# A change to a kernel

A Trainium2 kernel in Tile. Each change is traced through the code before it is run; then its result is given, and at the end why.

## The inputs

From the reference program:

~~~python
D_MODEL = 2048
BATCH = 1
SEQ = 256
DEPTH = 1
DEC_BATCH = 8
DEC_SEQ = 4
PAST_LEN = 2048
PAGE_SIZE = 128
D_MIX = D_MODEL
RWKV_WIDTH = D_MIX // 4
RWKV_HEAD = 64
RWKV_HEADS = RWKV_WIDTH // RWKV_HEAD
DECAY_LORA = 64
ICLR_LORA = 64
GATE_LORA = 128
RWKV_PROJ = 3 * RWKV_WIDTH + DECAY_LORA + ICLR_LORA + GATE_LORA
RWKV_SPLITS = (RWKV_WIDTH, 2 * RWKV_WIDTH, 3 * RWKV_WIDTH, 3 * RWKV_WIDTH + DECAY_LORA, 3 * RWKV_WIDTH + DECAY_LORA + ICLR_LORA)
GN_EPS = 64e-5
LRU_WIDTH = D_MIX // 4
LRU_BLOCKS = 8
LRU_BLOCK = LRU_WIDTH // LRU_BLOCKS
CONV_W = 4
RG_C = 8.0
ATTN_WIDTH = D_MIX - RWKV_WIDTH - LRU_WIDTH
ATTN_HEAD = 128
ATTN_HEADS = ATTN_WIDTH // ATTN_HEAD
DIL_PAIRS = ((128, 1), (512, 4), (2048, 16))
ATTN_WINDOW = 2048
N_BUCKETS = 32
REL_MAX_DIST = ATTN_WINDOW
N_IN = RWKV_PROJ + 2 * LRU_WIDTH + 3 * ATTN_WIDTH
D_FF = 4 * D_MODEL
RMS_EPS = 1e-6
NEG = -1e30
kernel_name = 'hybrid_rwkv7_rglru_dilated_attn_step'
~~~

The reference program's inputs, by name, type and shape:

~~~text
x_prompt: float32 [1, 256, 2048]
x_sample: float32 [8, 4, 2048]
state_rwkv_wkv: float32 [1, 8, 8, 64, 64]
state_rwkv_shift: float32 [1, 8, 1792]
state_lru_h: float32 [1, 8, 512]
state_lru_conv: float32 [1, 8, 3, 512]
cache_attn_k: float32 [1, 8, 2048, 8, 128]
cache_attn_v: float32 [1, 8, 2048, 8, 128]
rel_bias: float32 [32, 8]
norm_mix_pre: float32 [1, 2048]
norm_mix_post: float32 [1, 2048]
norm_ffn_pre: float32 [1, 2048]
norm_ffn_post: float32 [1, 2048]
w_in: float32 [1, 2048, 5888]
w_out: float32 [1, 2048, 2048]
rwkv_mu: float32 [1, 1792]
rwkv_w0: float32 [1, 512]
rwkv_w_up: float32 [1, 64, 512]
rwkv_a0: float32 [1, 512]
rwkv_a_up: float32 [1, 64, 512]
rwkv_g_up: float32 [1, 128, 512]
rwkv_k_k: float32 [1, 512]
rwkv_k_a: float32 [1, 512]
rwkv_r_k: float32 [1, 8, 64]
rwkv_lnx_g: float32 [1, 512]
rwkv_lnx_b: float32 [1, 512]
lru_conv_w: float32 [1, 4, 512]
lru_conv_b: float32 [1, 512]
lru_wa: float32 [1, 8, 64, 64]
lru_ba: float32 [1, 512]
lru_wx: float32 [1, 8, 64, 64]
lru_bx: float32 [1, 512]
lru_lambda: float32 [1, 512]
ffn_w1: float32 [1, 2048, 8192]
ffn_w2: float32 [1, 8192, 2048]
~~~

## The kernel

This version passes the check below. Parts that the changes do not touch are left out, as marked.

~~~python
import math
from contextlib import ExitStack
import numpy as np
import concourse.bass as bass
import concourse.tile as tile
from concourse import mybir
F32 = mybir.dt.float32
F32R = mybir.dt.float32r
AF = mybir.ActivationFunctionType
ALU = mybir.AluOpType
PSUM = bass.MemoryType.PSUM
D = 2048
NP_, NS = 256, 32
NT = NP_ + NS
NB = 8
# ... lines 16 to 21 left out
NEG = -1e30
SCALE = 128 ** -0.5
CDEC = math.exp(-0.5)
NKC = 896
NKEY = NKC + NS
# ... lines 27 to 39 left out
assert sorted(sum((k for _, k in PASSES), [])) == list(range(16))
RW, RH = 4, 3
PRIO = {"gen_sample_scores": 0, "gen_sample_pv": 0, "gen_prompt_pv": 0.5}
# ... lines 43 to 45 left out
NSTR, LAG = 2, 3
GATE = 'Q1'
POS = np.concatenate([np.array([p for p in range(1536) if p % 16 < 4]), np.arange(1536, 2048)])
PV = {}
_o = 0
for _n, _w in (("gpre", 16), ("gpost", 16), ("fpre", 16), ("fpost", 16), ("mu", 14), ("w0", 4), ("a0", 4),
               ("kk", 4), ("ka", 4), ("rk", 4), ("lnxg", 4), ("lnxb", 4), ("convw", 16), ("convb", 4),
               ("ba", 4), ("bx", 4), ("lam", 4), ("h0", 32), ("shift", 112), ("conv", 96)):
# ... lines 54 to 56 left out
CA = {}
_o = 0
for _n, _w in (("ident", 128), ("ones", 128), ("blk", 128), ("maskb", 8), ("sel", 32)):
    CA[_n] = (_o, _w)
    _o += _w
NCA = _o
# ... lines 63 to 67 left out
NCB = _o
def _bucket(d):
    d = np.asarray(d)
    dd = np.maximum(d, 1).astype(np.float32)
    large = 16 + (np.log(dd / np.float32(16)) / np.float32(math.log(128.0)) * np.float32(16)).astype(np.int32)
    return np.where(d < 16, d, np.minimum(large, 31))
def _lnn(d):
# ... lines 75 to 77 left out
    return np.where(n > 0, np.log(np.maximum(n, 1).astype(np.float64)), NEG).astype(np.float32)
def _consts():
    p = np.arange(128)
    ca = np.zeros((128, NCA), np.float32)
    def put(dst, tab, name, a):
        o, w = tab[name]
        dst[:, o:o + w] = a.reshape(128, w)
    put(ca, CA, "ident", np.eye(128))
    put(ca, CA, "ones", np.ones((128, 128)))
    put(ca, CA, "blk", (p[:, None] // 64 == p[None, :] // 64).astype(np.float32))
    put(ca, CA, "maskb", (p[:, None] % 8 == np.arange(8)[None]).astype(np.float32))
    sel = np.zeros((128, 32), np.float32)
    for e in range(2):
        sel[64 * e + 32:64 * e + 64] = np.eye(32)
    put(ca, CA, "sel", sel)
    cb = np.zeros((128, NCB), np.float32)
    s = p[:, None] % 64
    t = np.arange(64)[None]
    mm = np.concatenate([s < t, s <= t], axis=1).astype(np.float32)
    put(cb, CB, "matmask", mm)
    lv = []
    for m in (16, 32):
        lv.append((s // (2 * m) == t // (2 * m)) & (s % (2 * m) < m) & (t % (2 * m) >= m))
    put(cb, CB, "lvl", np.concatenate(lv, axis=1).astype(np.float32))
    put(cb, CB, "i64", (s == t).astype(np.float32))
# ... lines 103 to 105 left out
    put(cb, CB, "smask", np.concatenate([same & (r // 8 < c // 8), same & (r // 8 <= c // 8)], axis=1).astype(np.float32))
    dd = np.arange(384) - 128
    dv = np.maximum(dd, 0)
    oh_p = np.zeros((32, 384), np.float32)
    oh_p[_bucket(dv), np.arange(384)] = 1.0
    ln_p = np.broadcast_to(_lnn(dd)[None], (8, 384)).copy()
    oh_s = np.zeros((4, 32, NKEY), np.float32)
    ln_s = np.full((4, 8, NKEY), NEG, np.float32)
    for tq in range(4):
        dist = 2048 + tq - POS
        oh_s[tq, _bucket(dist), np.arange(NKC)] = 1.0
        ln_s[tq, :, :NKC] = _lnn(dist)[None]
        for tk in range(4):
            for b in range(8):
                col = NKC + tk * 8 + b
                d = tq - tk
                oh_s[tq, _bucket(max(d, 0)), col] = 1.0
                if d >= 0:
                    ln_s[tq, b, col] = _lnn(np.array([d]))[0]
# ... lines 125 to 131 stand in the diff
    "o_wkv_s": (128, 4, NB, 64),
    "o_shift_p": (128, 14),
    "o_shift_s": (128, 14, NB),
    "o_h_p": (128, 4),
    "o_h_s": (128, 4, NB),
    "o_conv_p": (128, 4, 3),
    "o_conv_s": (128, 4, 24),
    "o_k": (128, 8, NT),
    "o_v": (128, 8, NT),
}
def prepare(inputs):
# ... lines 143 to 146 left out
    x = np.concatenate([g["x_prompt"][0], xs], axis=0)
# ... lines 148 to 151 left out
    a["w_out"] = np.concatenate([wo[ks].reshape(len(ks), 128, -1, 8 // len(ks), 128).transpose(2, 1, 3, 0, 4).reshape(-1, 128, 1024)
                                 for _, ks in PASSES])
    a["w1"] = g["ffn_w1"][0].reshape(2, 8, 128, 64, 128).transpose(3, 0, 2, 1, 4).reshape(64, 2, 128, 1024)
    a["w2"] = g["ffn_w2"][0].reshape(NBLK, 2, 8, 128, 16, 128).transpose(0, 4, 1, 3, 2, 5).reshape(NBLK, 16, 2, 128, 1024)
    cols = {
# ... lines 157 to 165 left out
        "h0": g["state_lru_h"][0].reshape(NB, 4, 128).transpose(2, 1, 0).reshape(128, 32),
        "shift": g["state_rwkv_shift"][0].reshape(NB, 14, 128).transpose(2, 1, 0).reshape(128, 112),
        "conv": g["state_lru_conv"][0].reshape(NB, 3, 4, 128).transpose(3, 2, 1, 0).reshape(128, 96),
    }
    pv = np.zeros((128, NPV), np.float32)
# ... lines 171 to 173 left out
    a["lora"] = np.concatenate([
        np.concatenate([g["rwkv_w_up"][0], g["rwkv_a_up"][0]], axis=0), g["rwkv_g_up"][0]], axis=1)
    gates = np.zeros((128, 2, 4, 128), np.float32)
    for i, nm in enumerate(("lru_wa", "lru_wx")):
        for n in range(8):
            e = n % 2
            gates[64 * e:64 * e + 64, i, n // 2, 64 * e:64 * e + 64] = g[nm][0, n]
    a["gates"] = gates
    st = g["state_rwkv_wkv"][0].reshape(NB, 4, 2, 64, 64)
    a["wkv0"] = st.transpose(2, 4, 1, 0, 3).reshape(128, 4, NB, 64)
    kc = g["cache_attn_k"][0][:, POS]
    a["kc"] = kc.reshape(NB, 2, 448, 2, 4, 128).transpose(3, 0, 1, 5, 4, 2)
    vc = g["cache_attn_v"][0][:, POS]
    a["vc"] = vc.reshape(NB, 7, 128, 2, 4, 128).transpose(3, 0, 2, 1, 4, 5)
    rb = g["rel_bias"]
    a["rb"] = rb
    rx = np.zeros((4, 32, 2, 4, 4, 8), np.float32)
# ... lines 191 to 197 stand in the diff
    def samp(v):
        return np.ascontiguousarray(v.reshape(4, 8, *v.shape[1:]).swapaxes(0, 1))
    def vec(v):
        return v.transpose(*range(2, v.ndim), 1, 0).reshape(*v.shape[2:], -1)
    def st(v):
        v = v.reshape(2, 64, 4, -1, 64).transpose(3, 2, 0, 4, 1)
        return np.ascontiguousarray(v.reshape(v.shape[0], 8, 64, 64))[None]
    k = r["o_k"].transpose(2, 1, 0)
    v = r["o_v"].transpose(2, 1, 0)
    c = np.ascontiguousarray
# ... lines 208 to 217 left out
class Arena:
    def __init__(self, tiles):
        self.tiles = tiles
        self.free = [[(0, t.shape[1])] for t in tiles]
        self.live = {}
    def get(self, *dims, order=None, top=False):
# ... lines 224 to 227 left out
        for i in order:
            fits = [j for j, (o, w) in enumerate(self.free[i]) if w >= n]
# ... lines 230 to 248 left out
    def put(self, *aps):
        for ap in aps:
            i, o, n, _ = self.live.pop(id(ap))
            fr = sorted(self.free[i] + [(o, n)])
            out = []
            for o2, n2 in fr:
                if out and out[-1][0] + out[-1][1] == o2:
                    out[-1] = (out[-1][0], out[-1][1] + n2)
                else:
                    out.append((o2, n2))
            self.free[i] = out
class Banks:
# ... lines 261 to 263 left out
    def get(self):
        return self.b.pop(0) if self.b else None
    def put(self, *bs):
        self.b.extend(bs)
def build(tc, A, O):
    nc = tc.nc
    sy, dv, ac, po, pe = nc.sync, nc.vector, nc.scalar, nc.gpsimd, nc.tensor
    with ExitStack() as ctx:
# ... lines 272 to 276 left out
        dp = pool("dram", 1, space=bass.MemoryType.DRAM)
        ca = cp.tile([128, NCA], F32, name="ca")
# ... lines 279 to 291 left out
        ident = ca[:, CA["ident"][0]:][:, :128]
        ones = ca[:, CA["ones"][0]:][:, :128]
        blk = ca[:, CA["blk"][0]:][:, :128]
        maskb = ca[:, CA["maskb"][0]:][:, :8]
        sel = ca[:, CA["sel"][0]:][:, :32]
        def pvc(name, i=0, n=1):
            o, _ = PV[name]
            return pv[:, o + i:o + i + n]
        bt = psb.tile([128, 5, 512], F32, name="bt")
        banks = Banks(bt, 5)
# ... lines 302 to 305 left out
        arena = Arena([arx, ar1])
        facc = arm.rearrange("p (k t) -> p k t", k=KT)
        streams = [arm[:, 0:2304], arm[:, 2304:4608]] + [arena.get(2048, top=True) for _ in range(NSTR)]
        strx = streams[2:]
# ... lines 310 to 318 left out
        chunks += [A["w_in"][m, h] for m, h in in_seq]
        chunks += [A["w_out"][i] for i in range(32)]
        ffn_seq = []
        for j in range(NBLK):
            s1 = order_phase(16, 2, n1) if j == 0 else order_phase(16, 2, 0)
            ffn_seq.append(s1)
            if j == 0:
                halves |= set(range(len(chunks) + n1 - 1, len(chunks) + 2 * n1))
            chunks += [A["w1"][16 * j + m, h] for m, h in s1]
            chunks += [A["w2"][j, m, h] for m in range(16) for h in range(2)]
        st = {"dma": 0, "split": 0, "use": 0, "done": 0}
        w32, whi, wlo = {}, {}, {}
        def ensure_dma(n):
            while st["dma"] < min(n, len(chunks), st["split"] + RW):
                i = st["dma"]
                w32[i] = wp.tile([128, 8, 128], F32, name="w32", tag="w32")
                sy.dma_start(out=w32[i], in_=chunks[i].rearrange("p (k c) -> p k c", c=128))
                st["dma"] += 1
        def ensure_split(n):
            while st["split"] < min(n, len(chunks), st["done"] + RH):
                i = st["split"]
                ensure_dma(i + 1)
                t = w32.pop(i)
                h, l = ring_h[:, i % RH], ring_l[:, i % RH]
                for lo, hi in ((0, 4), (4, 8)) if i in halves else ((0, 8),):
                    ac.activation(out=h[:, lo:hi], in_=t[:, lo:hi], func=AF.Copy)
                    dv.tensor_tensor(out=l[:, lo:hi], in0=t[:, lo:hi], in1=h[:, lo:hi].bitcast(F32), op=ALU.subtract)
# ... lines 346 to 354 left out
        def sum_cols(ps, extra, srcs):
            pe.matmul(out=ps[:, 0:3], lhsT=ident, rhs=extra, start=True, stop=False)
            for j, src in enumerate(srcs):
                for i, lo, n in TOK:
                    pe.matmul(out=ps[:, i:i + 1], lhsT=src[:, lo:lo + n], rhs=ones[:, 0:1],
                              start=False, stop=(j == len(srcs) - 1 and i == 2))
        def spread_cols(ps, cols):
            for i, lo, n in ((0, 0, 128), (1, 128, 128), (2, 256, 32)):
                pe.matmul(out=ps[:, lo:lo + n], lhsT=cols[:, i:i + 1].to_broadcast([128, 128]),
                          rhs=ident[:, 128 - n:128], start=True, stop=True)
        def warm(n, lhsT, rhs):
            b = banks.get()
            for _ in range(n):
# ... lines 368 to 385 left out
        def take():
            while cred[0] < 1:
                yield 0
            cred[0] -= 1
# ... lines 390 to 405 left out
        def run_phase(seq, lead, half, X, evac, budget, before2=None):
# ... lines 407 to 409 left out
            while i < len(seq):
# ... lines 411 to 416 left out
                cis = [advance() for _ in grp]
                for mm, _ in grp:
# ... lines 419 to 429 left out
                for mm, hf in grp:
                    if hf == half - 1:
                        evac(mm, tiles.pop(mm))
                i += len(grp)
        po.memset(eps[:, 0:1], RMS_EPS)
        po.memset(eps[:, 1:2], GN_EPS)
        po.memset(rc[:, 9:12], float(D * RMS_EPS))
        po.memset(rs_a, 0.0)
        warm(10, rs_a[:, 0:128], rs_a[:, 128:256])
        ac.activation(out=sqt[0][:, 0:2], in_=eps, func=AF.Sqrt)
        ac.dma_start(out=pv, in_=A["pv"])
        x_t = arena.get(KT, NT, order=(0,))
        def load_x(lo, hi):
            sy.dma_start(out=x_t[:, lo:hi], in_=A["xT"][:, lo:hi])
        def load_w(i, lo, hi):
# ... lines 445 to 447 left out
            sy.dma_start(out=w32[i][:, lo:hi], in_=chunks[i].rearrange("p (k c) -> p k c", c=128)[:, lo:hi])
# ... lines 449 to 459 left out
        cb = arena.get(NCB)
# ... lines 461 to 484 left out
        sy.dma_start(out=ca, in_=A["c_a"])
# ... lines 486 to 490 left out
        po.tensor_tensor(out=sq[:, 0:4], in0=sq[:, 0:4], in1=sq[:, 4:8], op=ALU.add)
# ... lines 492 to 532 left out
        S = {}
# ... lines 534 to 537 left out
        def aw(*dims, **kw):
            while True:
                t = arena.get(*dims, **kw)
                if t is not None:
                    return t
                yield 0
        def bk(n=1):
            while len(banks.b) < n:
                yield 0
            return [banks.get() for _ in range(n)]
# ... lines 548 to 596 left out
        def gen_rwkv(hf):
            R = RS[hf]
# ... lines 599 to 731 left out
        def gen_form(hf):
            R = RS[hf]
# ... lines 734 to 762 left out
        def gen_inv(hf):
            R = RS[hf]
# ... lines 765 to 803 left out
        def gen_mats(hf, j):
            R = RS[hf]
# ... lines 806 to 862 left out
        def gen_chain(hf):
            R = RS[hf]
# ... lines 865 to 867 left out
            Y = R["Y"] = yield from aw(2, NT, top=True)
# ... lines 869 to 949 left out
        def gen_rwkv_sample(hf, SC, Vs):
            R = RS[hf]
# ... lines 952 to 995 left out
            m8 = maskb.unsqueeze(2).to_broadcast([128, NB, 64])
            for f in range(2):
                b, = yield from bk(1)
                for e in range(2):
                    re = slice(64 * e, 64 * e + 64)
                    pe.matmul(out=b[re], lhsT=AR[re, f].rearrange("p k t -> p (k t)"),
                              rhs=Z0[re, f].rearrange("p b v -> p (b v)"), start=True, stop=True)
                dv.tensor_tensor(out=Ab.rearrange("p (b v) -> p b v", b=NB), in0=b.rearrange("p (b v) -> p b v", b=NB),
                                 in1=m8, op=ALU.mult)
                banks.put(b)
                dv.tensor_reduce(out=AZ[:, f], in_=Ab.rearrange("p (b v) -> p v b", b=NB), axis=mybir.AxisListType.X,
                                 op=ALU.add)
                yield 0.9
            for it in range(5):
                b, = yield from bk(1)
                for f in range(2):
                    for e in range(2):
                        re = slice(64 * e, 64 * e + 64)
# ... lines 1014 to 1025 left out
            for f in range(2):
                for e in range(2):
                    re = slice(64 * e, 64 * e + 64)
                    pe.matmul(out=b[re, 32 * f:32 * f + 32], lhsT=AZ[re, f], rhs=sel[re], start=True, stop=True)
            ac.activation(out=R["Y"][:, :, tk], in_=v2(b, 32), func=AF.Copy)
# ... lines 1031 to 1033 left out
            for f in range(2):
                Av = Ab.rearrange("p (b v) -> p b v", b=NB)
                dv.tensor_tensor(out=Av, in0=UV[:, f].unsqueeze(1).to_broadcast([128, NB, 64]), in1=m8, op=ALU.mult)
                yield 0
                b, = yield from bk(1)
                for e in range(2):
                    re = slice(64 * e, 64 * e + 64)
                    pe.matmul(out=b[re], lhsT=BKT[re, f, 64 * e:64 * e + 64], rhs=Ab[re], start=True, stop=True)
                dv.tensor_tensor(out=Z0[:, f], in0=b.rearrange("p (b v) -> p b v", b=NB), in1=Z0[:, f], op=ALU.add)
                banks.put(b)
                dv.tensor_tensor(out=Z0[:, f], in0=Z0[:, f], in1=PS[:, f].unsqueeze(2).to_broadcast([128, NB, 64]),
                                 op=ALU.mult)
                yield 0.9
            sy.dma_start(out=O["o_wkv_s"][:, 2 * hf:2 * hf + 2], in_=Z0)
            arena.put(Z0, SM, AZ, UV, BKT, Ab, SC, Vs)
            R["Zs"] = True
        def gen_gn(hf):
            R = RS[hf]
            while not all(k in R for k in ("Yp", "Ys", "bv")):
                yield 0
            Y, bv = R["Y"], R["bv"]
# ... lines 1055 to 1062 left out
            for f in range(2):
                b, = yield from bk(1)
                pe.matmul(out=b[:, :NT], lhsT=blk, rhs=SQ[:, f], start=True, stop=True)
                ac.activation(out=SQ[:, f], in_=b[:, :NT], func=AF.Sqrt, scale=1.0 / 64, bias=eps[:, 1:2])
                banks.put(b)
            yield 1.0
            for f in range(2):
                dv.reciprocal(out=SQ[:, f], in_=SQ[:, f])
# ... lines 1071 to 1075 left out
            dv.tensor_tensor(out=Y, in0=Y, in1=bv, op=ALU.add)
# ... lines 1077 to 1087 left out
            arena.put(SQ, bv, R["AR"], R["PC"], R["PS"])
            S["R%d" % hf] = True
            if hf:
                arena.put(cb, lora, S["mw"], S["sg"], S["negs"], S["oneka"])
        xbt, gbt = {}, {}
        XW = 3 + 256 + 24 + 32
        def evac_lru(i, ps):
            if i < 4:
                t = must(XW)
                po.memset(t[:, 0:3], 0.0)
                po.tensor_copy(out=t[:, 259:283], in_=pvc("conv", 24 * i, 24))
                dv.tensor_tensor(out=t[:, 3:259], in0=ps[:, 0:256], in1=rs_in[:, 0:256], op=ALU.mult)
                dv.tensor_tensor(out=t[:, 283:315], in0=ps[:, 256:288], in1=rs_in[:, 256:288], op=ALU.mult)
                sy.dma_start(out=O["o_conv_p"][:, i], in_=t[:, 256:259])
                sy.dma_start(out=O["o_conv_s"][:, i], in_=t[:, 291:315])
# ... lines 1103 to 1107 left out
        def gen_lru():
            while "pre" not in S:
# ... lines 1110 to 1112 left out
            sy.dma_start(out=gt, in_=A["gates"])
# ... lines 1114 to 1121 left out
            ac.activation(out=s, in_=w, func=AF.Exp)
            dv.tensor_scalar(out=s2, in0=s, scalar1=2.0, scalar2=None, op0=ALU.add)
            dv.reciprocal(out=s2, in_=s2)
# ... lines 1125 to 1143 left out
            hs = yield from aw(4, NB)
            for pr in range(2):
# ... lines 1146 to 1151 left out
                for e in range(2):
# ... lines 1153 to 1156 left out
                    t = xbt.pop(i)
                    for lo, n, src, sh in ((0, 256, 0, 1), (256, 32, 259, 8)):
                        o = xc[:, lo:lo + n]
# ... lines 1160 to 1169 left out
                    ac.activation(out=gr, in_=b0[:, :NT], func=AF.Exp, scale=-1.0, bias=nb[:, 0, i:i + 1])
                    ac.activation(out=gi, in_=b1[:, :NT], func=AF.Tanh, scale=0.5, bias=nb[:, 1, i:i + 1])
# ... lines 1172 to 1176 left out
                    ac.activation(out=gr, in_=gr, func=AF.Exp, scale=nc8[:, i:i + 1])
                    dv.tensor_scalar(out=tmp, in0=gi, scalar1=1.0, scalar2=None, op0=ALU.add)
                    dv.reciprocal(out=tmp, in_=tmp)
# ... lines 1180 to 1183 left out
                    g = gbt.pop(i)
# ... lines 1185 to 1192 left out
                for e in range(2):
# ... lines 1194 to 1199 left out
                    hp_ = pvc("h0", 8 * i, 8)
                    for q in range(4):
                        o = slice(256 + 8 * q, 264 + 8 * q)
# ... lines 1203 to 1211 left out
            sy.dma_start(out=O["o_h_p"], in_=hfin)
            sy.dma_start(out=O["o_h_s"], in_=hs)
            arena.put(gt, sm, hfin, hs)
            S["L"] = True
        QKV = {}
        def att_out(h):
            if 8 + h not in YT:
                YT[8 + h] = yield from aw(NT, top=True)
            return YT[8 + h]
        def evac_qkv(which, i, ps):
# ... lines 1222 to 1225 left out
            S["mark"] = po.tensor_copy(out=S[which + "s"][:, i], in_=t[:, 256:288])
            QKV[which, i] = t
            S[which + "n"] = i + 1
            if which != "q":
                sy.dma_start(out=O["o_" + which][:, i], in_=t)
        def gen_tables():
            while "pre" not in S:
                yield 0
            SS = yield from aw(2, NKEY)
            rb = yield from aw(8)
            ohp = yield from aw(384)
            lnp = yield from aw(384)
            sy.dma_start(out=rb[0:32], in_=A["rb"])
            sy.dma_start(out=ohp[0:32], in_=A["c_ohp"])
            sy.dma_start(out=lnp[0:8], in_=A["c_lnp"])
            for _ in range(2):
                yield 0
            b, = yield from bk(1)
            pe.matmul(out=b[0:8, 0:384], lhsT=rb[0:32], rhs=ohp[0:32], start=True, stop=True)
            dv.tensor_tensor(out=lnp[0:8], in0=b[0:8, 0:384], in1=lnp[0:8], op=ALU.add)
# ... lines 1246 to 1254 stand in the diff
            rx = yield from aw(2, 128)
            ohs = yield from aw(NKEY)
            lns = yield from aw(NKEY)
            sy.dma_start(out=rx, in_=A["rx"])
            sy.dma_start(out=ohs, in_=A["c_ohs"])
            sy.dma_start(out=lns, in_=A["c_lns"])
            for _ in range(3):
                yield 0
            for g in range(2):
                for lo, n in ((0, 464), (464, 464)):
                    b, = yield from bk(1)
                    pe.matmul(out=b[:, :n], lhsT=rx[:, g], rhs=ohs[:, lo:lo + n], start=True, stop=True)
                    dv.tensor_tensor(out=SS[:, g, lo:lo + n], in0=b[:, :n], in1=lns[:, lo:lo + n], op=ALU.add)
# ... lines 1268 to 1271 left out
        def gen_sample_scores():
            kst = {}
            seq = [(g, b, hf) for g in range(2) for hf in range(2) for b in range(NB)]
            def pre(n):
                for i in range(n):
                    if i < len(seq) and i not in kst:
                        if i and i - 1 not in kst:
                            return
                        if not streams:
                            return
                        buf = streams.pop(0)
                        t = buf[:, 0:1792].rearrange("p (h n) -> p h n", h=4)
                        after(po.dma_start(out=t, in_=A["kc"][seq[i]]), S["mark"])
                        kst[i] = (t, buf)
            while "SS" not in S:
                yield 0
            SS = S["SS"]
            for g in range(2):
                while S.get("qn", 0) < 4 * g + 4:
                    if S.get("qn", 0) >= 2:
                        pre(LAG)
                    yield 0
                qs = S["qs"]
                qz = yield from aw(4, NB, 32)
                po.memset(qz, 0.0)
                for h in range(4):
                    q0 = qz[:, h, 0, 0:1]
                    po.tensor_copy(out=bass.AP(tensor=q0.tensor, offset=q0.offset, ap=[list(q0.ap[0]), [33, NB], [8, 4]]),
                                   in_=qs[:, 4 * g + h].rearrange("p (t b) -> p b t", b=NB))
# ... lines 1301 to 1320 stand in the diff
                while S.get("kn", 0) < 4 * g + 4:
                    yield 0
                bn, = yield from bk(1)
                for h in range(4):
                    pe.matmul(out=bn[32 * h:32 * h + 32, 0:32], lhsT=qs[:, 4 * g + h],
                              rhs=S["ks"][:, 4 * g + h], start=True, stop=True)
                sl = SS[:, g, NKC:NKEY]
                dv.scalar_tensor_tensor(out=sl, in0=bn[:, 0:32], scalar=SCALE, in1=sl, op0=ALU.mult, op1=ALU.add)
                banks.put(bn)
                arena.put(qz)
# ... lines 1331 to 1333 left out
        def gen_sample_soft(g):
            SS = S["SS"]
            st_ = yield from aw(4)
            dv.tensor_reduce(out=st_[:, 0:1], in_=SS[:, g], axis=mybir.AxisListType.X, op=ALU.max)
            dv.tensor_scalar(out=st_[:, 0:1], in0=st_[:, 0:1], scalar1=-1.0, scalar2=None, op0=ALU.mult)
            ac.activation(out=SS[:, g], in_=SS[:, g], func=AF.Exp, bias=st_[:, 0:1], accum_out=st_[:, 1:2])
            dv.reciprocal(out=st_[:, 2:3], in_=st_[:, 1:2])
            dv.tensor_scalar(out=SS[:, g], in0=SS[:, g], scalar1=st_[:, 2:3], scalar2=None, op0=ALU.mult)
            PT = yield from aw(8, 128)
            yield 0
            for half in range(2):
                b, = yield from bk(1)
                for q in range(4):
                    kt = 4 * half + q
                    n = 128 if kt < 7 else 32
                    pe.transpose(b[0:n, 128 * q:128 * q + 128], SS[:, g, 128 * kt:128 * kt + n], ident)
                if half == 0:
                    ac.activation(out=PT[:, 0:4], in_=b.rearrange("p (a b) -> p a b", a=4), func=AF.Copy)
                else:
                    ac.activation(out=PT[:, 4:7], in_=b[:, 0:384].rearrange("p (a b) -> p a b", a=3), func=AF.Copy)
                    ac.activation(out=PT[0:32, 7], in_=b[0:32, 384:512], func=AF.Copy)
# ... lines 1355 to 1357 left out
            S["PT%d" % g] = PT
        def gen_sample_pv():
            vst = {}
            seq = [(g, b, kg) for g in range(2) for b in range(NB) for kg in range(2)]
            def pre(n):
                for i in range(n):
                    if i < len(seq) and i not in vst:
                        if i and i - 1 not in vst:
                            return
                        g, b, kg = seq[i]
                        w = (4, 3)[kg]
                        if not streams:
                            return
                        buf = streams.pop(0)
                        t = buf[:, 0:w * 512].rearrange("p (k h d) -> p k h d", k=w, h=4)
                        po.dma_start(out=t, in_=A["vc"][g, b][:, 4 * kg:4 * kg + w])
                        vst[i] = (t, buf)
            for g in range(2):
                while "PT%d" % g not in S:
                    yield 0
                acc = yield from aw(128)
# ... lines 1379 to 1408 stand in the diff
                bn, = yield from bk(1)
                for h in range(4):
                    pe.transpose(bn[0:32, 128 * h:128 * h + 128], S["vs"][:, 4 * g + h], ident)
                ac.activation(out=VS[0:32], in_=bn[0:32].rearrange("p (h d) -> p h d", h=4), func=AF.Copy)
                banks.put(bn)
                yield 0.3
                bn, = yield from bk(1)
                for h in range(4):
                    pe.matmul(out=bn[32 * h:32 * h + 32, 0:128], lhsT=PT[0:32, 7, 32 * h:32 * h + 32],
                              rhs=VS[0:32, h], start=True, stop=True)
# ... lines 1419 to 1422 left out
                pe.transpose(bb[:, 0:128], acc, ident)
                for h in range(4):
                    oh = yield from att_out(4 * g + h)
                    ac.activation(out=oh[:, 256:288], in_=bb[:, 32 * h:32 * h + 32], func=AF.Copy)
                banks.put(bb)
                arena.put(acc, PT, VS)
                S["SG%d" % g] = True
                if "PG%d" % g in S:
                    S["G%d" % g] = True
                yield 0.3
            arena.put(*strx)
            arena.put(S["vs"])
# ... lines 1435 to 1522 stand in the diff
        gens += [gen_lru()]
        def evac_in(s, ps):
            i = ORDER[s]
            if i < 14:
                evac_rwkv(i, ps)
            elif i < 22:
                evac_lru(i - 14, ps)
            else:
                w, h = "qkv"[(i - 22) // 8], (i - 22) % 8
                if "att" not in S:
                    S["att"] = True
                    gens.extend([gen_sample_scores(), gen_sample_pv(), gen_prompt_attn(), gen_prompt_pv()])
# ... lines 1535 to 1543 left out
        macc_t = [must(4, NT, order=(1,)) for _ in range(4)]
# ... lines 1545 to 1548 left out
        def run_out(pi, evac, budget):
# ... lines 1550 to 1553 left out
            for i, k in enumerate(ks):
                ac.activation(out=hh[:, o + i], in_=YT[k], func=AF.Copy)
# ... lines 1556 to 1578 left out
        def ev1(m, ps):
            if m % 2:
                ac.activation(out=macc(m), in_=ps, func=AF.Copy)
# ... lines 1582 to 1592 left out
        for q in range(4):
            sy.dma_start(out=x_t[:, 4 * q:4 * q + 4], in_=A["xT"][:, 4 * q:4 * q + 4])
        def gain(m):
            ac.activation(out=macc(m), in_=macc(m), func=AF.Copy, scale=pvc("gpost", m))
# ... lines 1597 to 1612 left out
        warm(2, sqt[1][:, 0:128], ident)
        ac.activation(out=rc[:, 0:3], in_=ps[:, 0:3], func=AF.Sqrt, scale=1.0 / D)
        dv.reciprocal(out=rc[:, 0:3], in_=rc[:, 0:3])
        ps = psm.tile([128, NT], F32, name="mm", tag="mm")
        spread_cols(ps, rc[:, 0:3])
        warm(8, rc[:, 0:1].to_broadcast([128, 128]), ident)
        def prep_x(k):
            (dv if k < 2 else po).tensor_tensor(out=macc(k), in0=macc(k), in1=rs_a if k else ps, op=ALU.mult)
            if k == 0:
                ac.activation(out=rs_a, in_=ps, func=AF.Copy)
# ... lines 1623 to 1636 left out
        def gen_ffnorm():
            for _ in range(12):
# ... lines 1639 to 1653 left out
        gens.append(gen_ffnorm())
        def ev_w1(m, ps):
# ... lines 1656 to 1658 left out
            ac.activation(out=fh[:, m], in_=f, func=AF.Copy)
            dv.tensor_tensor(out=fl[:, m], in0=f, in1=fh[:, m].bitcast(F32), op=ALU.subtract)
        def ev_w2(j):
            def ev(m, ps):
                if j == 0:
                    ac.activation(out=facc[:, m], in_=ps, func=AF.Copy)
                else:
                    dv.tensor_tensor(out=facc[:, m], in0=ps, in1=facc[:, m], op=ALU.add)
                if j == NBLK - 1:
                    sq = sqt[m % 2] if m else ssa
                    ac.activation(out=sq, in_=facc[:, m], func=AF.Square)
                    ac.activation(out=facc[:, m], in_=facc[:, m], func=AF.Copy, scale=pvc("fpost", m))
# ... lines 1671 to 1679 left out
        ac.activation(out=rc[:, 0:3], in_=ps[:, 0:3], func=AF.Sqrt, scale=1.0 / D)
        dv.reciprocal(out=rc[:, 0:3], in_=rc[:, 0:3])
        ps = psm.tile([128, NT], F32, name="mm", tag="mm")
        spread_cols(ps, rc[:, 0:3])
        for lo, n, en in FIN:
            sl = slice(lo, lo + n)
            e = po if en else dv
            e.tensor_tensor(out=facc[:, sl], in0=facc[:, sl], in1=(rs_a if lo else ps).unsqueeze(1).to_broadcast([128, n, NT]), op=ALU.mult)
            if lo == 0:
                ac.activation(out=rs_a, in_=ps, func=AF.Copy)
            e.tensor_tensor(out=x_t[:, sl], in0=x_t[:, sl], in1=facc[:, sl], op=ALU.add)
            (ac if en else sy).dma_start(out=O["o_y"][:, sl], in_=x_t[:, sl])
def make(arrays):
    import concourse.bacc as bacc
    nc = bacc.Bacc("TRN2", target_bir_lowering=False, num_devices=1)
    A = {n: nc.dram_tensor("in_" + n, a.shape, mybir.dt.from_np(a.dtype), kind="ExternalInput").ap() for n, a in arrays.items()}
    O = {n: nc.dram_tensor(n, s, F32, kind="ExternalOutput").ap() for n, s in OUTS.items()}
    with tile.TileContext(nc) as tc:
        build(tc, A, O)
# ... lines 1699 to 1705 left out
~~~

## The check

Each version is built for the chip and then run in the instruction-level simulator with its race detector on. The run must end, and the outputs must be finite and agree with the reference within bounds. A version can fail by a data race, a semaphore race, a deadlock, NaN or inf, wrong values, a read of memory that it has not written, or a refusal by the build. The simulator fills memory that was never written with NaN and refuses most reads of bytes that still belong to an earlier tile. Tile gives a tile its slot at its first write; tiles of one tag take their slots in the order in which the code first writes them, while other ready work may be reordered; a deadlock over slots is found when the kernel is built. The race detector takes semaphore waits and drains, with what follows from them, as order. Queue order serves between TensorE's matmuls and transposes, except in the row-tile case below; on another engine it does not order a compute instruction's write after an earlier compute instruction's read, whatever the distance. It also counts as data races, when nothing orders them, two engines on one PSUM bank and 32-partition quadrant, reads included; two matmuls from different row tiles of one tiling mode into one bank and quadrant; and two Pool instructions in which different Q7 cores both read or both write the same 16 partitions, the cores being counted from each operand's start partition. A wait on an engine's compute instruction covers its earlier compute instructions. Most reads of SBUF or PSUM bytes last written under another tensor's name are refused, padding included.

## Change 1, to the kernel above

~~~diff
--- before.py
+++ after.py
@@ -125,7 +125,7 @@
     oh_s = oh_s.reshape(128, NKEY)
     ln_s = ln_s.reshape(32, NKEY)
     ln_s = np.tile(ln_s, (4, 1))
-    return ca, cb, oh_p, ln_p, oh_s, ln_s, np.eye(128, dtype=np.float32)[::-1].copy()
+    return ca, cb, oh_p, ln_p, oh_s, ln_s
 OUTS = {
     "o_y": (128, KT, NT),
     "o_wkv_p": (128, 4, 64),
@@ -191,7 +191,7 @@
     for tq in range(4):
         rx[tq, :, :, :, tq, :] = rb.reshape(32, 2, 4)[:, :, :, None]
     a["rx"] = rx.reshape(128, 2, 128)
-    a["c_a"], a["c_b"], a["c_ohp"], a["c_lnp"], a["c_ohs"], a["c_lns"], a["c_j"] = _consts()
+    a["c_a"], a["c_b"], a["c_ohp"], a["c_lnp"], a["c_ohs"], a["c_lns"] = _consts()
     return {k: np.ascontiguousarray(v) for k, v in a.items()}
 def finish(r):
     y = r["o_y"].transpose(2, 1, 0).reshape(NT, D)
@@ -1246,9 +1246,6 @@
             banks.put(b)
             dtab = dp.tile([8, 384], F32, name="dtab")
             po.dma_start(out=dtab, in_=lnp[0:8])
-            jm = yield from aw(128)
-            sy.dma_start(out=jm, in_=A["c_j"])
-            S["jm"] = jm
             S["dtab"] = dtab[:, 0:128]
             yield 0.7
             arena.put(rb, ohp, lnp)
@@ -1301,20 +1298,22 @@
                 yield 0
                 for hf in range(2):
                     bh, = yield from bk(1)
-                    for b in range(NB):
-                        i = (g * 2 + hf) * NB + b
-                        pre(i + 1 + LAG)
-                        yield from take()
-                        while i not in kst:
+                    for b2 in range(0, NB, 2):
+                        i = (g * 2 + hf) * NB + b2
+                        for _ in range(2):
+                            yield from take()
+                            pre(i + 2 + LAG)
+                        while i not in kst or i + 1 not in kst:
                             yield 0
-                            pre(i + 1)
-                        t, buf = kst[i]
-                        for h in range(4):
-                            pe.matmul(out=bh[32 * h:32 * h + 32, 0:448], lhsT=qz[:, h, b], rhs=t[:, h],
-                                      start=(b == 0), stop=(b == NB - 1))
-                        streams.append(buf)
-                        kst[i] = None
-                        yield 0.85
+                            pre(i + 2)
+                        for b in (b2, b2 + 1):
+                            t, buf = kst[i + b - b2]
+                            for h in range(4):
+                                pe.matmul(out=bh[32 * h:32 * h + 32, 0:448], lhsT=qz[:, h, b], rhs=t[:, h],
+                                          start=(b == 0), stop=(b == NB - 1))
+                            streams.append(buf)
+                            kst[i + b - b2] = None
+                        yield 1.7
                     sl = SS[:, g, 448 * hf:448 * hf + 448]
                     dv.scalar_tensor_tensor(out=sl, in0=bh[:, 0:448], scalar=SCALE, in1=sl, op0=ALU.mult, op1=ALU.add)
                     banks.put(bh)
@@ -1379,30 +1378,29 @@
                 PT = S["PT%d" % g]
                 for b in range(NB):
                     bb, = yield from bk(1)
+                    i = (g * NB + b) * 2
+                    for _ in range(2):
+                        yield from take()
+                        pre(i + 2 + LAG)
+                    while i not in vst or i + 1 not in vst:
+                        yield 0
+                        pre(i + 2)
                     for kg in range(2):
-                        i = (g * NB + b) * 2 + kg
-                        pre(i + 1 + LAG)
-                        yield from take()
-                        while i not in vst:
-                            yield 0
-                            pre(i + 1)
-                        t, buf = vst[i]
+                        t, buf = vst[i + kg]
                         for q in range((4, 3)[kg]):
                             kt = 4 * kg + q
                             for h in range(4):
                                 pe.matmul(out=bb[32 * h:32 * h + 32, 0:128], lhsT=PT[:, kt, 32 * h:32 * h + 32],
                                           rhs=t[:, q, h], start=(kt == 0), stop=(kt == 6))
                         streams.append(buf)
-                        vst[i] = None
-                        if kg == 0:
-                            yield 1.2
+                        vst[i + kg] = None
                     if b == 0:
                         dv.tensor_scalar(out=acc, in0=bb[:, 0:128], scalar1=maskb[:, 0:1], scalar2=None, op0=ALU.mult)
                     else:
                         dv.scalar_tensor_tensor(out=acc, in0=bb[:, 0:128], scalar=maskb[:, b:b + 1], in1=acc,
                                                 op0=ALU.mult, op1=ALU.add)
                     banks.put(bb)
-                    yield 1.0
+                    yield 2.2
                 while S.get("vn", 0) < 4 * g + 4:
                     yield 0
                 VS = yield from aw(4, 128)
@@ -1435,88 +1433,87 @@
         def gen_prompt_attn():
             while "dtab" not in S:
                 yield 0
-            d0, jm = S["dtab"], S["jm"]
-            hbs = {}
+            d0 = S["dtab"]
+            tabs = {}
             def load(h):
-                t = yield from aw(2, 128)
-                for i in range(2):
-                    po.dma_start(out=t[:, i], in_=bass.AP(tensor=d0.tensor, offset=d0.offset + 384 * h + 1 + 128 * i,
-                                                          ap=[[1, 128], [1, 128]]))
-                hbs[h] = t
+                t = yield from aw(2, 2, 128)
+                for e in range(2):
+                    po.dma_start(out=t[:, e], in_=bass.AP(tensor=d0.tensor, offset=d0.offset + 384 * (h + e) + 1,
+                                                          ap=[[1, 128], [128, 2], [1, 128]]))
+                tabs[h] = t
             yield from load(0)
-            for _ in range(6):
-                yield 0
-            for h in range(8):
-                TB = yield from aw(256)
-                if h < 7:
-                    yield from load(h + 1)
+            for h0 in range(0, 8, 2):
+                if h0 < 6:
+                    yield from load(h0 + 2)
+                while ("k", h0 + 1) not in QKV:
+                    yield 0
+                TB = tabs.pop(h0)
+                P = yield from aw(2, 3, 128)
+                s_ = yield from aw(16)
+                bs = yield from bk(2)
+                for e in range(2):
+                    b, qt, kt = bs[e], QKV.pop(("q", h0 + e)), QKV.pop(("k", h0 + e))
+                    pe.matmul(out=b[:, 0:128], lhsT=qt[:, 0:128], rhs=kt[:, 127::-1], start=True, stop=True)
+                    pe.matmul(out=b[:, 128:384], lhsT=qt[:, 128:256], rhs=kt[:, 255::-1], start=True, stop=True)
+                    bv = b[:, 0:384].rearrange("p (a b) -> p a b", a=3)
+                    for lo, n in ((0, 1), (1, 2)):
+                        dv.scalar_tensor_tensor(out=P[:, e, lo:lo + n], in0=bv[:, lo:lo + n], scalar=SCALE, in1=TB[:, e, 0:n],
+                                                op0=ALU.mult, op1=ALU.add)
+                    arena.put(qt, kt)
+                banks.put(*bs)
+                arena.put(TB)
+                parts = [(e, sl) for e in range(2) for sl in (slice(0, 1), slice(1, 3))]
+                for i, (e, sl) in enumerate(parts):
+                    dv.tensor_reduce(out=s_[:, i:i + 1], in_=P[:, e, sl], axis=mybir.AxisListType.XY, op=ALU.max)
+                dv.tensor_scalar(out=s_[:, 0:4], in0=s_[:, 0:4], scalar1=-1.0, scalar2=None, op0=ALU.mult)
+                for i, (e, sl) in enumerate(parts):
+                    ac.activation(out=P[:, e, sl], in_=P[:, e, sl], func=AF.Exp, bias=s_[:, i:i + 1], accum_out=s_[:, 4 + i:5 + i])
+                dv.reciprocal(out=s_[:, 8:12], in_=s_[:, 4:8])
+                for i, (e, sl) in enumerate(parts):
+                    dv.tensor_scalar(out=P[:, e, sl], in0=P[:, e, sl], scalar1=s_[:, 8 + i:9 + i], scalar2=None, op0=ALU.mult)
+                yield 1.4
+                PT = yield from aw(2, 3, 128)
+                bs = yield from bk(2)
+                for e in range(2):
+                    for i in range(3):
+                        pe.transpose(bs[e][:, 128 * i:128 * i + 128], P[:, e, i], ident)
+                    ac.activation(out=PT[:, e], in_=bs[e][:, 0:384].rearrange("p (a b) -> p a b", a=3), func=AF.Copy)
+                banks.put(*bs)
+                arena.put(P, s_)
+                QKV["p", h0] = PT
+                yield 0.8
+        def gen_prompt_pv():
+            for h0 in range(0, 8, 2):
+                while ("v", h0 + 1) not in QKV or ("p", h0) not in QKV:
+                    yield 0
+                PT = QKV.pop(("p", h0))
+                VP = yield from aw(2, 2, 128)
                 b, = yield from bk(1)
-                for i in range(2):
-                    pe.transpose(b[:, 128 * i:128 * i + 128], hbs[h][:, i], jm)
-                ac.activation(out=TB, in_=b[:, 0:256], func=AF.Copy)
+                for e in range(2):
+                    vt = QKV.pop(("v", h0 + e))
+                    for j in range(2):
+                        pe.transpose(b[:, 256 * e + 128 * j:256 * e + 128 * j + 128], vt[:, 0:256][:, 128 * j:128 * j + 128][:, ::-1], ident)
+                    arena.put(vt)
+                ac.activation(out=VP, in_=b.rearrange("p (e j d) -> p e j d", e=2, j=2), func=AF.Copy)
                 banks.put(b)
-                arena.put(hbs.pop(h))
-                while ("k", h) not in QKV:
-                    yield 0
-                qt, kt = QKV.pop(("q", h)), QKV.pop(("k", h))
-                P = yield from aw(3, 128)
-                s_ = yield from aw(8)
-                yield 0.2
+                yield 0.6
+                o0 = yield from att_out(h0)
+                o1 = yield from att_out(h0 + 1)
                 b, = yield from bk(1)
-                pe.matmul(out=b[:, 0:128], lhsT=qt[:, 0:128], rhs=kt[:, 0:128], start=True, stop=True)
-                pe.matmul(out=b[:, 128:384], lhsT=qt[:, 128:256], rhs=kt[:, 0:256], start=True, stop=True)
-                near, far = TB[:, 0:128], TB[:, 128:256]
-                for blkq, tb in ((0, near), (1, far), (2, near)):
-                    dv.scalar_tensor_tensor(out=P[:, blkq], in0=b[:, 128 * blkq:128 * blkq + 128], scalar=SCALE, in1=tb,
-                                            op0=ALU.mult, op1=ALU.add)
-                banks.put(b)
-                arena.put(TB, qt, kt)
-                sls = (slice(0, 1), slice(1, 3))
-                for i, sl in enumerate(sls):
-                    dv.tensor_reduce(out=s_[:, i:i + 1], in_=P[:, sl], axis=mybir.AxisListType.XY, op=ALU.max)
-                dv.tensor_scalar(out=s_[:, 0:2], in0=s_[:, 0:2], scalar1=-1.0, scalar2=None, op0=ALU.mult)
-                for i, sl in enumerate(sls):
-                    ac.activation(out=P[:, sl], in_=P[:, sl], func=AF.Exp, bias=s_[:, i:i + 1], accum_out=s_[:, 2 + i:3 + i])
-                dv.reciprocal(out=s_[:, 4:6], in_=s_[:, 2:4])
-                for i, sl in enumerate(sls):
-                    dv.tensor_scalar(out=P[:, sl], in0=P[:, sl], scalar1=s_[:, 4 + i:5 + i], scalar2=None, op0=ALU.mult)
-                yield 0.7
-                PT = yield from aw(3, 128)
-                b, = yield from bk(1)
-                for i in range(3):
-                    pe.transpose(b[:, 128 * i:128 * i + 128], P[:, i], ident)
-                ac.activation(out=PT, in_=b[:, 0:384].rearrange("p (a b) -> p a b", a=3), func=AF.Copy)
-                banks.put(b)
-                arena.put(P, s_)
-                QKV["p", h] = PT
-                yield 0.4
-            arena.put(jm)
-        def gen_prompt_pv():
-            outs = {}
-            for h in range(8):
-                while ("v", h) not in QKV or ("p", h) not in QKV:
-                    yield 0
-                vt, PT = QKV.pop(("v", h)), QKV.pop(("p", h))
-                VP = yield from aw(2, 128)
-                b, = yield from bk(1)
-                for j in range(2):
-                    pe.transpose(b[:, 128 * j:128 * j + 128], vt[:, 128 * j:128 * j + 128], ident)
-                ac.activation(out=VP, in_=b[:, 0:256].rearrange("p (j d) -> p j d", j=2), func=AF.Copy)
-                banks.put(b)
-                arena.put(vt)
-                yield 0.3
-                oh = yield from att_out(h)
-                b, = yield from bk(1)
-                pe.matmul(out=b[:, 0:256], lhsT=VP[:, 0], rhs=PT[:, 0:2], start=True, stop=False)
-                pe.matmul(out=b[:, 128:256], lhsT=VP[:, 1], rhs=PT[:, 2], start=False, stop=True)
-                ac.activation(out=oh[:, 0:256], in_=b[:, 0:256], func=AF.Copy)
+                for e in range(2):
+                    o = 256 * e
+                    pe.matmul(out=b[:, o:o + 128], lhsT=VP[:, e, 0], rhs=PT[:, e, 0], start=True, stop=True)
+                    pe.matmul(out=b[:, o + 128:o + 256], lhsT=VP[:, e, 0], rhs=PT[:, e, 2], start=True, stop=False)
+                    pe.matmul(out=b[:, o + 128:o + 256], lhsT=VP[:, e, 1], rhs=PT[:, e, 1], start=False, stop=True)
+                for e, oh in enumerate((o0, o1)):
+                    ac.activation(out=oh[:, 0:256], in_=b[:, 256 * e:256 * e + 256], func=AF.Copy)
                 banks.put(b)
                 arena.put(VP, PT)
-                if h % 4 == 3:
-                    S["PG%d" % (h // 4)] = True
-                    if "SG%d" % (h // 4) in S:
-                        S["G%d" % (h // 4)] = True
-                yield 0.7
+                if h0 % 4 == 2:
+                    S["PG%d" % (h0 // 4)] = True
+                    if "SG%d" % (h0 // 4) in S:
+                        S["G%d" % (h0 // 4)] = True
+                yield 1.4
         gens += [gen_prenorm(), gen_tables(), gen_lora()]
         for hf in range(2):
             gens += [gen_rwkv(hf), gen_form(hf), gen_inv(hf), gen_mats(hf, 0), gen_mats(hf, 1), gen_chain(hf), gen_gn(hf)]
~~~

### Trace

1. The diff, in order.
   - `_consts` and `prepare`: the reversal matrix and input `c_j` go.
   - `gen_tables`: `jm`, its load and `S["jm"]` go.
   - `gen_sample_scores`: two stream buffers per trip, two `take()` calls, bank `bh`.
   - `gen_sample_pv`: both `kg` pieces of one batch handled together, bank `bb`.
   - `gen_prompt_attn`: pairs of heads; tables `t` of (2,2,128), `P` and `PT` of (2,3,128), `s_` of 16, two banks, keys read backwards.
   - `gen_prompt_pv`: pairs of heads, values read backwards, `VP` of (2,2,128), one full bank for two heads.

2. Removal of `c_j`. The return has six values and the unpacking has six names. The printed readers of `jm` were `gen_prompt_attn` and its final `arena.put(jm)`, both gone. No wait for other data went with the load.

3. Stream indices in the scores. For g=0, hf=0, b2=0, i=0; `seq[0]` and `seq[1]` are batches 0 and 1. For g=0, hf=1, b2=6, i=14 covers batches 6 and 7; for g=1, hf=1, b2=6, i=30 covers 30 and 31. `seq` is ordered g, hf, b, so the product form matches. `t, buf = kst[i + b - b2]` gives i, then i+1. `start=(b == 0)` and `stop=(b == NB - 1)` still occur once per bank. Both versions take 32 credits.

4. Can needing two buffers at once lock the two sample generators? Printed code puts two `arm` slices and two arena pieces in `streams`, four in all. `pre` loads without gaps, so a holder of two buffers has i and i+1. If both generators are in their loops, both cannot be stuck below two while four are in use.

5. The harder case is a generator that prefetches and then waits elsewhere. PV at g=0, b=7 has i=14 and calls `pre(19)`, allowing indices 14 to 18. Four buffers cap it at 14, 15, 16, 17. It returns 14 and 15, then waits for `PT1` holding at most 16 and 17. Scores for g=1 needs two, and two exist. The mirror: scores ends g=0 at i=14 holding at most 16 and 17, and PV has two for its first batch. The count is tight at exactly two each, and it closes: the unprocessed pair always occupies half of the four.

6. Buffer reuse. `streams.append(buf)` follows the four matmuls (scores) or the sixteen or twelve (PV), and a later `po.dma_start` writes the same tile; Tile records the accesses of that tile and places the wait. `S["mark"]` exists, since `pre` runs only after `qn` reaches 2.

7. Table addresses. `dtab[h, x]` is the bias for distance x-128. Partition p, column c, reads x = 1 + 128i + p + c. With keys reversed, the near key is 127-c, distance p-127+c, so x = p+c+1: i=0. The far distance is 128+p-(127-c) = p+c+1, so x = p+c+129: i=1. The largest x is 1+128+127+127 = 383, inside the row of 384, and row 7 ends in bounds. The DMA takes partitions from dim 0 of the SBUF side and repeats only the source, which the Trainium skill allows (a source may repeat).

8. Score blocks. `kt[:, 127::-1]` is keys 127 to 0. `kt[:, 255::-1]` puts keys 255 to 128 in block 1 and 127 to 0 in block 2. So block order is near, near, far; the old order was near, far, near. `TB[:, e, 0:n]` for (0,1) gives near, and for (1,2) gives near, far. Shapes are [128, n, 128] on both inputs, one of them PSUM, legal for the vector engine.

9. Softmax. `parts` has four entries: maxima in columns 0 to 3, sums in 4 to 7, reciprocals in 8 to 11; each is written before its read and columns 12 to 15 are never read. Query tile 1 is blocks 1 and 2 together, as needed. The negation covers exactly 0:4.

10. PV order. `PT[:, e, 0]` is tile 0; `PT[:, e, 1]` holds reversed keys of tile 1; `PT[:, e, 2]` reversed keys of tile 0. `VP[:, e, j]` is the transpose of block j with tokens reversed, so its rows match. The products pair `VP 0` with `PT 0` and `PT 2`, and `VP 1` with `PT 1`. This is right for all three.

11. Does `start=True` on several groups in one bank lose a sum? The Trainium skill's PSUM page says that such a matmul clears written bits over the whole bank in its quadrants. For e=0: columns 0:128 close in one matmul; columns 128:256 open, then accumulate at once. For e=1 the next start comes after that group has stopped. Could the start for e=1 be scheduled inside the open group? Both e=0 operands, `VP` and `PT[:, 0]`, are ready together, so the accumulate is ready in its place, ahead of the e=1 matmuls. No group is open across a clear.

12. Banks. `bk(2)` takes nothing until two of five are free, so it does not hold one while waiting. The sample generators can hold one each across `take()`. The pair uses different banks; copies of one bank while the next is written are on separate banks, and Tile serialises engines within a bank. `b.rearrange("p (e j d)")` covers 512 columns, all written by four transposes.

13. Negative steps. Moving operands and transpose inputs are SBUF fp32 reads along the free dimension, with partitions unchanged on dim 0. The Trainium skill lists negative column steps for weights under fast load and measures a backward SBUF step on another engine; it names no ban for these fp32 operands. How the slicing treats `127::-1` is builder behaviour; ordinary slice meaning gives 128 elements.

14. Handoffs and space. The wait on `("k", h0 + 1)` and on `("v", h0 + 1)` serves both heads if projections come in head order; `ORDER` is left out. Flags `PG0` and `PG1` are set at h0=2 and 6. At its peak the attention body holds about 2064 columns (next table, `P`, `s_`, `PT`), where the old one held about 1160 with `jm`. The arena's sizes and `must` are left out, so a total cannot be formed; `aw` waits for space instead of failing.

15. Weighing. Index algebra, bits and buffer counts all close. What stays open is arena pressure, which could stall the build, and the backward slices. The riskiest new access is the reversed key read paired with the direct table, closed by `offset=d0.offset + 384 * (h + e) + 1` with the block order near, near, far. The forecast is a pass.

Verdict before the run: it passes the check (chance of passing: 77 in 100).

### Result

The version was refused by the build.

~~~text
AssertionError: matmul: the stationary operand (lhsT) lowers to [[21736, 128], [-1, 128]], whose free dimension has a negative step; the compiler back end reads the stationary operand back to front, so lhsT cannot be reversed (the compiler back end: "RHS AP cannot have negative stride")
  line 1533, in build: run_phase(in_seq, n3, 2, Xh, evac_in, BUDGET, in_second)
  line 423, in run_phase: pump(budget)
  line 403, in pump: spent += next(g)
  line 1495, in gen_prompt_pv: pe.transpose(b[:, 256 * e + 128 * j:256 * e + 128 * j + 128], vt[:, 0:256][:, 128 * j:128 * j + 128][:, ::-1], ident)
~~~

## Trying a fix

The message refuses a matmul whose stationary operand has free step -1 over 128 elements; its traceback ends at `pe.transpose` in `gen_prompt_pv`. The input of a transpose is the stationary operand, and the change gave it `[:, ::-1]`. Step 13 treated it as an ordinary read. The values were reversed because `kt[:, 127::-1]` and `kt[:, 255::-1]` put keys backwards in `P`, to match the direct table. Reversing `P` in its transpose would meet the same refusal. The repair must align keys and values without a reversed stationary operand or the removed matrix. Reading `TB` backwards on the vector engine does so: key y of the far, near pair needs flat column 255-y. Natural block order is near, far, near, so PV must pair `VP 0` with `PT 1` and `VP 1` with `PT 2`.

~~~diff
--- before.py
+++ after.py
@@ -1454,9 +1454,10 @@
                 for e in range(2):
                     b, qt, kt = bs[e], QKV.pop(("q", h0 + e)), QKV.pop(("k", h0 + e))
-                    pe.matmul(out=b[:, 0:128], lhsT=qt[:, 0:128], rhs=kt[:, 127::-1], start=True, stop=True)
-                    pe.matmul(out=b[:, 128:384], lhsT=qt[:, 128:256], rhs=kt[:, 255::-1], start=True, stop=True)
-                    bv = b[:, 0:384].rearrange("p (a b) -> p a b", a=3)
+                    pe.matmul(out=b[:, 0:128], lhsT=qt[:, 0:128], rhs=kt[:, 0:128], start=True, stop=True)
+                    pe.matmul(out=b[:, 128:384], lhsT=qt[:, 128:256], rhs=kt[:, 0:256], start=True, stop=True)
+                    tf = TB[:, e].rearrange("p a b -> p (a b)")
                     for lo, n in ((0, 1), (1, 2)):
-                        dv.scalar_tensor_tensor(out=P[:, e, lo:lo + n], in0=bv[:, lo:lo + n], scalar=SCALE, in1=TB[:, e, 0:n],
+                        dv.scalar_tensor_tensor(out=P[:, e, lo:lo + n].rearrange("p a b -> p (a b)"),
+                                                in0=b[:, 128 * lo:128 * (lo + n)], scalar=SCALE, in1=tf[:, 128 * n - 1::-1],
                                                 op0=ALU.mult, op1=ALU.add)
                     arena.put(qt, kt)
@@ -1493,5 +1494,5 @@
                     vt = QKV.pop(("v", h0 + e))
                     for j in range(2):
-                        pe.transpose(b[:, 256 * e + 128 * j:256 * e + 128 * j + 128], vt[:, 0:256][:, 128 * j:128 * j + 128][:, ::-1], ident)
+                        pe.transpose(b[:, 256 * e + 128 * j:256 * e + 128 * j + 128], vt[:, 128 * j:128 * j + 128], ident)
                     arena.put(vt)
                 ac.activation(out=VP, in_=b.rearrange("p (e j d) -> p e j d", e=2, j=2), func=AF.Copy)
@@ -1504,6 +1505,6 @@
                     o = 256 * e
                     pe.matmul(out=b[:, o:o + 128], lhsT=VP[:, e, 0], rhs=PT[:, e, 0], start=True, stop=True)
-                    pe.matmul(out=b[:, o + 128:o + 256], lhsT=VP[:, e, 0], rhs=PT[:, e, 2], start=True, stop=False)
-                    pe.matmul(out=b[:, o + 128:o + 256], lhsT=VP[:, e, 1], rhs=PT[:, e, 1], start=False, stop=True)
+                    pe.matmul(out=b[:, o + 128:o + 256], lhsT=VP[:, e, 0], rhs=PT[:, e, 1], start=True, stop=False)
+                    pe.matmul(out=b[:, o + 128:o + 256], lhsT=VP[:, e, 1], rhs=PT[:, e, 2], start=False, stop=True)
                 for e, oh in enumerate((o0, o1)):
                     ac.activation(out=oh[:, 0:256], in_=b[:, 256 * e:256 * e + 256], func=AF.Copy)
~~~

Every stationary operand of the two prompt generators now runs forward, and keys and values share their natural order. The near slice starts at 127 and the far, near slice at 255, both ending at column 0 of the flat table. No tile or bank is added. The remaining risks are the backward vector read and faults the early refusal hid: arena space for paired heads, the shared stream buffers and credits. These weigh more than the index arithmetic, which closes. Chance of passing: 72 in 100.

The patched version passed the check.

The run confirms that the build accepts the three hunks together and that the outputs agree; the patched version was not run on a chip. No hunk was tested alone. The patch cures the fault for the check and adds no wait. It gives up the backward key read and keeps the removed matrix out. A backward vector copy of `vt` before its transpose, at the cost of a tile, is another place, untried.

## Why change 1 failed

The Trainium skill's TensorE page gives a transpose as `out = in.T @ identity` and a matmul as `lhsT.T @ rhs`, so the data being transposed is the stationary operand. That its free dimension may not have a negative step comes from the message. The skill's fast-load row lists negative column steps but excludes fp32, and this operand is fp32. Before the change, `vt` was transposed forwards and the reversal sat in `jm`, passed as the identity operand.

On a chip. The build refuses this version, so no program exists and nothing reaches a chip.

The trace in hindsight. Step 13 went wrong. It wrote "Moving operands and transpose inputs are SBUF fp32 reads along the free dimension" and concluded that the skill "names no ban for these fp32 operands". That put two roles in one class: `kt` is passed as `rhs=`, while the input of `pe.transpose` is stationary. It also leaned on the absence of a rule, after citing a fast-load row whose conditions exclude fp32. Quoting `[:, ::-1]` and asking which operand it becomes would have isolated the one reversed stationary read; the rule against it had to be known.

Step 10's order algebra is right, but it took the reversed `VP` as obtainable. Step 15 named the reversed keys as the riskiest access and did not name the values. The recounted numbers hold: a largest table index of 383, four stream buffers, and 2064 against 1160 columns. The patched version keeps the 2064 and still built, so the arena pressure that step 15 left open did not stop it.

To carry over. When a change reverses an operand of a TensorE instruction, work out whether it becomes `lhsT` or `rhs`, counting a transpose's data as `lhsT`. In this build a reversed fp32 `rhs` was traced without a refusal and a reversed `lhsT` was refused.
